# A change to a kernel

A Trainium2 kernel in Tile. Each change is traced through the code before it is run; then its result is given, and at the end why.

## The inputs

From the reference program:

~~~python
D_MODEL = 1024
BATCH = 1
SEQ = 512
DEPTH = 1
N_META = 16
BLOCK = 128
PAD_FRONT = BLOCK - N_META
WINDOW = 128
HEAD_DIM = 64
N_Q_HEADS = D_MODEL // HEAD_DIM
N_KV_HEADS = max(1, N_Q_HEADS // 8)
GQA_GROUP = N_Q_HEADS // N_KV_HEADS
ATT_WIDTH = N_Q_HEADS * HEAD_DIM
KV_WIDTH = N_KV_HEADS * HEAD_DIM
ROPE_THETA = 10000.0
RWKV_HEAD = 64
RWKV_HEADS = D_MODEL // RWKV_HEAD
RWKV_WIDTH = RWKV_HEADS * RWKV_HEAD
LORA_W = max(32, int(round(1.8 * D_MODEL ** 0.5 / 32)) * 32)
LORA_A = max(32, int(round(1.8 * D_MODEL ** 0.5 / 32)) * 32)
LORA_G = max(32, int(round(0.6 * D_MODEL ** 0.8 / 32)) * 32)
RWKV_COLS = 3 * RWKV_WIDTH + LORA_W + LORA_A + LORA_G
GN_EPS = 64e-5
GATE_COLS = 2 * D_MODEL
IN_COLS = ATT_WIDTH + 2 * KV_WIDTH + RWKV_COLS + GATE_COLS
D_FF = int(round(8 * D_MODEL / 3 / 256)) * 256
RMS_EPS = 1e-6
NEG = -1e30
kernel_name = "hybrid_swa_sink_rwkv7_macaron_meta"
_first_inputs = setup_inputs
~~~

The reference program's inputs, by name, type and shape:

~~~text
x: float32 [1, 512, 1024]
meta_tokens: float32 [16, 1024]
norm_ffn1: float32 [1, 1024]
ffn1_w_in: float32 [1, 1024, 5632]
ffn1_w_out: float32 [1, 2816, 1024]
norm_mix: float32 [1, 1024]
w_in: float32 [1, 1024, 6688]
rwkv_mu: float32 [1, 3360]
sinks: float32 [1, 16]
w0: float32 [1, 1024]
w2: float32 [1, 64, 1024]
a0: float32 [1, 1024]
a2: float32 [1, 64, 1024]
g2: float32 [1, 160, 1024]
k_k: float32 [1, 1024]
k_a: float32 [1, 1024]
r_k: float32 [1, 16, 64]
lnx_w: float32 [1, 1024]
lnx_b: float32 [1, 1024]
w_attn_branch: float32 [1, 1024, 1024]
w_rwkv_branch: float32 [1, 1024, 1024]
w_out: float32 [1, 1024, 1024]
norm_ffn2: float32 [1, 1024]
ffn2_w_in: float32 [1, 1024, 5632]
ffn2_w_out: float32 [1, 2816, 1024]
norm_final: float32 [1024]
~~~

## The kernel

This version passes the check below. Parts that the changes do not touch are left out, as marked.

~~~python
from contextlib import ExitStack
import numpy as np
import concourse.bass as bass
import concourse.tile as tile
from concourse import mybir
from concourse._compat import with_exitstack
F32 = mybir.dt.float32
F32R = mybir.dt.float32r
BF16 = mybir.dt.bfloat16
I32 = mybir.dt.int32
AF = mybir.ActivationFunctionType
OP = mybir.AluOpType
AX = mybir.AxisListType
PSUM = bass.MemoryType.PSUM
P = 128
D = 1024
KD = D // P
NMETA = 16
SEQ = 512
# ... lines 20 to 41 stand in the diff
SCW = 17 + NCH * 65
VEC = {}
_o = 0
for _n, _w in (("g1", 8), ("gm", 8), ("g2", 8), ("gf", 8), ("mul", 3), ("muk", 8), ("mur", 8), ("muv", 8), ("w0", 8),
               ("a0", 8), ("kk", 8), ("ka", 8), ("rk", 8), ("lw", 8), ("lb", 8), ("sink", 8)):
    VEC[_n] = _o
    _o += _w
# ... lines 49 to 56 stand in the diff
def win_cols():
    o = 0
    q0, k0, v0 = 0, 1024, 1152
    r0 = 1280
    rk, rv, wd, ad, gd = r0 + 1024, r0 + 2048, r0 + 3072, r0 + 3136, r0 + 3200
# ... lines 62 to 76 left out
class Ctx:
    pass
@with_exitstack
def hybrid_layer(ctx: ExitStack, tc: tile.TileContext, a, phases="all"):
    nc = tc.nc
    g = Ctx()
    const = ctx.enter_context(tc.tile_pool(name="const", bufs=1))
    wp = ctx.enter_context(tc.tile_pool(name="wp", bufs=3))
    vec = const.tile([P, NV], F32, name="vec")
    con = const.tile([P, NCON], F32, name="con")
    mean = const.tile([P, 1], F32, name="mean")
    nc.gpsimd.memset(mean, 1.0 / D)
    up = ctx.enter_context(tc.tile_pool(name="up", bufs=1))
    def V(n, j=0):
        return vec[:, VEC[n] + j:VEC[n] + j + 1]
    def C(n):
# ... lines 93 to 124 stand in the diff
        return [pt[:, 0, :]], [slice(0, 512)], pt[:, 0, :]
    class Norm:
        def __init__(self, n, gain, tmp, operand=True):
            self.n, self.gain, self.tmp = n, gain, tmp
            if operand:
                self.uh = up.tile([P, KD, NT], F32R, name="uh")
                self.ul = up.tile([P, KD, NT], F32R, name="ul")
            self.rstd = up.tile([P, NT], F32, name="rstd")
            self.operand = operand
        def tile(self, k, h, square=True):
            n = self.n
            if self.operand:
                nc.scalar.activation(out=self.uh[:, k, :n], in_=h, func=AF.Identity, scale=V(self.gain, k))
                nc.vector.scalar_tensor_tensor(out=self.ul[:, k, :n], in0=h, scalar=V(self.gain, k), in1=self.uh[:, k, :n].bitcast(F32),
                                               op0=OP.mult, op1=OP.subtract)
            if square:
                self.square(k, h)
        def square(self, k, h):
# ... lines 143 to 146 left out
            else:
                sq = self.tmp.tile([P, NT], F32, name="rms_sq", tag="t")[:, :n]
# ... lines 149 to 165 left out
    def split(x, hi, lo):
        nc.scalar.copy(out=hi, in_=x)
        nc.vector.tensor_tensor(out=lo, in0=x, in1=hi.bitcast(F32), op=OP.subtract)
    def ffn(h, n, nm, w_in, w_out, gain, squares=None):
        with ExitStack() as es:
            big = es.enter_context(tc.tile_pool(name="ffn", bufs=1))
            tmp = es.enter_context(tc.tile_pool(name="ffn_t", bufs=4))
            ps2 = es.enter_context(tc.tile_pool(name="ffn_ps", bufs=3, space=PSUM))
# ... lines 174 to 178 left out
                pg = ps2.tile([P, 2, 512], F32, name="dn")
                og, cuts, vg = outs_of(pg, n)
                dense(og, w_in[j, :, 0], nm.uh, nm.ul, KD, cuts)
                pu = ps2.tile([P, 2, 512], F32, name="dn")
# ... lines 183 to 199 left out
                po = ps2.tile([P, 2, 512], F32, name="dn")
# ... lines 201 to 209 left out
    def rsqrt(pool, x, n, eps, cap=3e38, tag="n", scale=1.0):
        y = pool.tile([P, 16], F32, name=tag + "y")[:, :n]
        t = pool.tile([P, 16], F32, name=tag + "t")[:, :n]
        if eps:
            xs = pool.tile([P, 16], F32, name=tag + "x")[:, :n]
            nc.vector.tensor_scalar(out=xs, in0=x, scalar1=eps, scalar2=None, op0=OP.add)
            x = xs
        nc.vector.tensor_scalar(out=y.bitcast(I32), in0=x.bitcast(I32), scalar1=-0.5, scalar2=1597463007.0, op0=OP.mult, op1=OP.add)
        for c in (-3.0, -12.0, -768.0):
            nc.vector.tensor_mul(out=t, in0=y, in1=x)
            nc.vector.tensor_mul(out=t, in0=t, in1=y)
            nc.vector.scalar_tensor_tensor(out=y, in0=t, scalar=c, in1=y, op0=OP.add, op1=OP.mult)
        nc.vector.tensor_scalar(out=y, in0=y, scalar1=-scale / 8192, scalar2=cap, op0=OP.mult, op1=OP.min)
        return y
    dram = ctx.enter_context(tc.tile_pool(name="dram", bufs=1, space=bass.MemoryType.DRAM))
# ... lines 225 to 228 left out
    REAL = slice(NMETA, NT)
    ident = C("ident")
    LO, HI = slice(0, 64), slice(64, 128)
    HALVES = [slice(0, HT), slice(HT, NT)]
    FULL = [REAL]
    def mixer(nm):
        uh, ul, rstd = nm.uh, nm.ul, nm.rstd
        es = ctx.enter_context(ExitStack())
        cp = es.enter_context(tc.tile_pool(name="mx_c", bufs=1))
        ring = es.enter_context(tc.tile_pool(name="mx_r", bufs=2))
        tp = es.enter_context(tc.tile_pool(name="mx_t", bufs=1))
        sp = es.enter_context(tc.tile_pool(name="mx_s", bufs=2))
        ap = es.enter_context(tc.tile_pool(name="mx_a", bufs=2))
        ps = es.enter_context(tc.tile_pool(name="mx_ps", bufs=2, space=PSUM))
        dsc = es.enter_context(tc.tile_pool(name="mx_d", bufs=2, space=bass.MemoryType.DRAM))
        def bank(tag):
            return ps.tile([P, 512], F32, name="p" + tag, tag=tag, bufs=BANKS[tag])
# ... lines 246 to 263 stand in the diff
        nc.vector.tensor_scalar(out=omka, in0=vec[:, VEC["ka"]:VEC["ka"] + 8], scalar1=-1.0, scalar2=1.0, op0=OP.mult, op1=OP.add)
# ... lines 265 to 276 stand in the diff
            tm = sp.tile([P, NT + 2], F32, name="tm", bufs=1)
            nc.gpsimd.memset(tm[:M, 0:1], 0.0)
            mu = vec[:M, VEC["mul"] + mu_i:VEC["mul"] + mu_i + 1]
            for c, pt in dense_it(src, HALVES, M):
                if pt is None:
                    yield
                    continue
                nc.vector.tensor_mul(out=o[:M, c], in0=rstd[:M, c], in1=pt)
                nc.scalar.activation(out=tm[:M, c.start + 1:c.stop + 1], in_=o[:M, c], func=AF.Identity, scale=mu)
                nc.vector.scalar_tensor_tensor(out=o[:M, c], in0=o[:M, c], scalar=omm[:M, mu_i:mu_i + 1], in1=tm[:M, c],
# ... lines 287 to 301 stand in the diff
            nc.vector.tensor_mul(out=t4, in0=x1, in1=s)
            nc.gpsimd.tensor_sub(out=t1, in0=t1, in1=t2)
            nc.gpsimd.tensor_add(out=t3, in0=t3, in1=t4)
            return t1, t3
        def qkv():
            rc, rs = T("al"), T("sx")
            nc.sync.dma_start(out=rc, in_=a["rc"])
# ... lines 309 to 333 stand in the diff
                for hf in range(2):
                    for c, pt in dense_it(a["win"][T_Q + 2 * gq + hf], FULL):
                        if pt is None:
                            yield
# ... lines 338 to 381 stand in the diff
                                                           scalar=NEG, op0=OP.add, op1=OP.max, accum_out=mx[:, hp:hp + 1])
                        yield
                    sink = vec[:, VEC["sink"] + 4 * kv:VEC["sink"] + 4 * kv + 4]
                    nm = ap.tile([P, 4], F32, name="nm")
                    sm = ap.tile([P, 4], F32, name="sm")
# ... lines 387 to 391 left out
                    for hp in range(4):
                        nc.scalar.activation(out=st[:, hp, :n], in_=st[:, hp, :n], func=AF.Exp, bias=nm[:, hp:hp + 1],
                                             accum_out=rsum[:, hp:hp + 1])
                    nc.vector.tensor_add(out=rsum, in0=rsum, in1=sm)
                    nc.vector.reciprocal(out=rsum, in_=rsum)
                    for hp in range(4):
# ... lines 398 to 419 stand in the diff
            for i in range(2 * KD):
                for c, pt in dense_it(a["win"][T_G + i], FULL):
# ... lines 422 to 509 stand in the diff
            G.g1 = [ring.tile([P, NCH + 1, P], F32, name="g1e", bufs=RB["g1"]), ring.tile([P, NCH + 1, P], F32, name="g1o", bufs=RB["g1"])]
            G.g2 = ring.tile([P, NCH + 1, CH], F32, name="gg2", bufs=RB["g2"])
            G.gy = [ring.tile([P, NCH, CH], F32, name="gye", bufs=RB["gy"]), ring.tile([P, NCH, CH], F32, name="gyo", bufs=RB["gy"])]
            KBT = ring.tile([P, NCH + 1, P], F32, name="kbt", bufs=1)
# ... lines 514 to 516 left out
            for h, U in ((0, LO), (1, HI)):
                g1 = G.g1[h]
# ... lines 519 to 530 left out
            rkk = E1[:, :SEQ]
# ... lines 532 to 539 left out
            for h, U, Vr in ((0, LO, HI), (1, HI, LO)):
                g1, gy = G.g1[h], G.gy[h]
# ... lines 542 to 560 left out
                nc.sync.dma_start(out=G.Ls[17 * h:17 * h + 9].rearrange("c s t -> s c t"), in_=G.g2[u:u + 32, :, 0:32])
                nc.sync.dma_start(out=G.Ls[17 * h + 9:17 * h + 17].rearrange("c s t -> s c t"), in_=G.g2[u + 32:u + 64, 1:, 32:64])
            for x in late:
                mask(*x)
# ... lines 565 to 572 stand in the diff
            nc.gpsimd.memset(G.W[HI, 0, 0, :], 0.0)
            nc.gpsimd.memset(G.W[LO, 0, 1, :], 0.0)
            for c0, n in ((0, 1), (1, 4), (5, 4)):
                pt = bank("s")
# ... lines 577 to 580 left out
                for i in range(n):
                    c = c0 + i
                    t0, m = (0, NMETA) if c == 0 else (NMETA + CH * (c - 1), CH)
# ... lines 584 to 588 left out
        def stage_i(j, G):
            Xs = dsc.tile([34, 33, 32], F32, name="Xs")
            LT = sp.tile([102, 32, 32], F32, name="LT", bufs=1)
            X = sp.tile([102, 11, 32], F32, name="X", bufs=1)
# ... lines 593 to 599 stand in the diff
                nc.vector.tensor_tensor(out=tmp[:, :n, :w], in0=LT[:, c:c + 1, c + 1:32].to_broadcast([102, n, w]),
                                        in1=X[:, :n, c:c + 1].to_broadcast([102, n, w]), op=OP.mult)
                nc.vector.tensor_add(out=X[:, :n, c + 1:32], in0=X[:, :n, c + 1:32], in1=tmp[:, :n, :w])
                if c % 8 == 7:
# ... lines 604 to 606 left out
            G.xt = ring.tile([P, NCH + 1, CH], F32, name="xt", bufs=RB["xt"])
# ... lines 608 to 615 left out
            yield from pause("inv")
            yield from assemble(G)
        def assemble(G):
            x11 = sp.tile([P, NCH, 32], F32, name="x11", bufs=1)
# ... lines 620 to 633 stand in the diff
                    nc.tensor.matmul(pt[u:u + 32, 32 * c:32 * c + 32], w1[u + 32:u + 64, c, :], G.xt[u + 32:u + 64, c + 1, 32:64],
                                     start=True, stop=True)
                nc.scalar.copy(out=G.xt[u:u + 32, 1:, 32:64], in_=pt[u:u + 32, 0:256].rearrange("p (c x) -> p c x", x=32))
            yield
        def stage_b(j, G):
            py = G.py = bank("y")
            nc.tensor.matmul(py, zb, zb[:, 0:1].to_broadcast([1, 512]), start=True, stop=False)
            W = G.W
# ... lines 642 to 645 left out
            for c in range(NCH + 1):
                pz = bank("c")[:, :CH]
                z = sp.tile([P, CH], F32, name="z")
                for h, U, Vr in heads:
                    K = Vr if c == 0 else slice(0, P)
# ... lines 651 to 665 left out
                if c < NCH:
# ... lines 667 to 669 left out
                    for h, U, Vr in heads:
                        if c == 0:
                            nc.vector.tensor_scalar(out=W[U, 1, h, :], in0=pS[U], scalar1=G.f[U, 0:1], scalar2=None, op0=OP.mult)
                        else:
                            nc.vector.scalar_tensor_tensor(out=W[U, c + 1, h, :], in0=pS[U], scalar=G.f[U, c:c + 1], in1=sf[U],
                                                           op0=OP.mult, op1=OP.add)
                for h, U, Vr in heads:
                    if c > 0:
                        nc.tensor.matmul(yout(c, h), G.gy[h][:, c - 1, :], W[:, c, h, :], start=False, stop=(c >= NCH - 1 and h == 1))
# ... lines 679 to 684 stand in the diff
            s1, s2 = sp.tile([P, 8], F32, name="gs1"), sp.tile([P, 8], F32, name="gs2")
            for q, gr in enumerate(grp):
                nc.scalar.activation(out=ys[:, gr], in_=py[:, gr], func=AF.Copy, accum_out=s1[:, q:q + 1])
            nc.vector.tensor_scalar(out=s1, in0=s1, scalar1=-1.0 / CH, scalar2=None, op0=OP.mult)
# ... lines 689 to 693 left out
            for q, gr in enumerate(grp):
                nc.vector.tensor_scalar(out=yn[:, gr], in0=ys[:, gr], scalar1=s1[:, q:q + 1], scalar2=rv[:, q:q + 1], op0=OP.add,
                                        op1=OP.mult)
            yield
            pt = bank("t")
# ... lines 699 to 705 stand in the diff
            nc.sync.dma_start(out=gb, in_=a["g2b"][:, P * j:P * j + P])
            pt = bank("t")
            nc.tensor.matmul(pt, ga, sg1[:, REAL], start=True, stop=False)
            nc.tensor.matmul(pt, gb, sg2[:, REAL], start=False, stop=True)
# ... lines 710 to 763 stand in the diff
        hp = es.enter_context(tc.tile_pool(name="hp", bufs=1))
        h = hp.tile([P, KD, NT], F32, name="h")
        t0 = es.enter_context(tc.tile_pool(name="t0", bufs=2))
        nm = Norm(NT, "gm" if phases == "mix" else "g1", t0)
        for k in range(KD):
# ... lines 769 to 775 left out
        else:
            for k in range(KD):
                nm.square(k, h[:, k, :])
            with tc.tile_pool(name="mx0", bufs=2, space=PSUM) as p:
# ... lines 780 to 785 left out
    with ExitStack() as es:
        hp = es.enter_context(tc.tile_pool(name="hp3", bufs=1))
        h = hp.tile([P, KD, SEQ], F32, name="h")
        nc.sync.dma_start(out=h, in_=hD[:, :, REAL])
        with ExitStack() as e2:
            bp = e2.enter_context(tc.tile_pool(name="br", bufs=1))
            tp = e2.enter_context(tc.tile_pool(name="br_t", bufs=8))
            ps2 = e2.enter_context(tc.tile_pool(name="br_ps", bufs=4, space=PSUM))
            xh, xl = [], []
            for p in (bp, up, bp):
                xh.append(p.tile([P, KD, NT], F32R, name="uh")[:, :, :SEQ] if p is up else p.tile([P, KD, SEQ], F32R, name="xh%d" % len(xh)))
                xl.append(p.tile([P, KD, NT], F32R, name="ul")[:, :, :SEQ] if p is up else p.tile([P, KD, SEQ], F32R, name="xl%d" % len(xl)))
# ... lines 798 to 806 left out
                    pt = ps2.tile([P, 2, 512], F32, name="dn")
# ... lines 808 to 816 left out
                pt = ps2.tile([P, 2, 512], F32, name="dn")
# ... lines 818 to 833 left out
def constants():
    c = np.zeros((P, NCON), np.float32)
    def put(n, x):
        c[:x.shape[0], CON[n]:CON[n] + x.shape[1]] = x
    put("ident", np.eye(P, dtype=np.float32))
    i = np.arange(P)[:, None] % CH
    jj = np.arange(192)[None, :]
    win = np.where((jj > i) & (jj <= 128 + i), 0.0, 8 * NEG).astype(np.float32)
    z = np.zeros((P, NMETA), np.float32)
# ... lines 843 to 859 stand in the diff
    ang = np.arange(NT, dtype=np.float32)[None, :] * inv[:, None]
    return np.tile(np.cos(ang), (4, 1)).astype(np.float32), np.tile(np.sin(ang), (4, 1)).astype(np.float32)
def prepare(x, meta_tokens, norm_ffn1, ffn1_w_in, ffn1_w_out, norm_mix, w_in, rwkv_mu, sinks, w0, w2, a0, a2, g2, k_k, k_a,
            r_k, lnx_w, lnx_b, w_attn_branch, w_rwkv_branch, w_out, norm_ffn2, ffn2_w_in, ffn2_w_out, norm_final):
# ... lines 864 to 873 left out
    mu = rwkv_mu[0]
    for n, y in (("g1", norm_ffn1), ("gm", norm_mix), ("g2", norm_ffn2), ("gf", norm_final), ("mul", mu[3072:]),
                 ("muk", mu[1024:2048]), ("mur", mu[:1024]), ("muv", mu[2048:3072]), ("w0", w0), ("a0", a0), ("kk", k_k),
                 ("ka", k_a), ("rk", r_k), ("lw", lnx_w), ("lb", lnx_b)):
# ... lines 878 to 884 stand in the diff
        d[f"w{n}in"] = np.ascontiguousarray(np.stack([t[:KF], t[KF:]], 2))
        d[f"w{n}out"] = pack_w(wo[0])
# ... lines 887 to 893 stand in the diff
        d[n] = pack_w(w[0])
    return d
def kernel(**inputs):
    import concourse.bacc as bacc
# ... lines 898 to 909 left out
~~~

## The check

Each version is built for the chip and then run in the instruction-level simulator with its race detector on. The run must end, and the outputs must be finite and agree with the reference within bounds. A version can fail by a data race, a semaphore race, a deadlock, NaN or inf, wrong values, a read of memory that it has not written, or a refusal by the build. The simulator fills memory that was never written with NaN and refuses most reads of bytes that still belong to an earlier tile. Tile gives a tile its slot at its first write; tiles of one tag take their slots in the order in which the code first writes them, while other ready work may be reordered; a deadlock over slots is found when the kernel is built.

## Change 1, to the kernel above

~~~diff
--- before.py
+++ after.py
@@ -20,22 +20,23 @@
 NT = NMETA + SEQ
 HT = NT // 2
 DFF = 2816
+KW = 4
 KF = DFF // P
 NJ = 8
 CH = 64
 NCH = SEQ // CH
 NEG = -1e30
-TBUFS = {"k": 2, "r": 2, "v": 2, "sx": 2, "al": 2}
+TBUFS = {"k": 2, "r": 2, "v": 2, "sx": 2, "al": 2, "E2": 2, "kn": 2}
 BANKS = {"dn": 2, "att": 1, "s": 2, "c": 1, "t": 1, "y": 1}
-STEP = 8
-WBUFS = (3, 2, 2)
-RB = {"g1": 3, "gy": 2, "g2": 2, "W": 2, "kb": 2, "xt": 2, "bv": 2}
+ORDER = "lkdsnrve"
+WBUFS = (3, 4, 4)
+RB = {"g1": 3, "gy": 2, "g2": 2, "W": 2, "kb": 2, "xt": 2}
 COUNTS = []
-PAUSE = {"sq": 1, "rn": 1, "el": 1, "inv": 1, "x11": 1, "w1": 1}
-WEIGHT = {"stage_a1": 1, "stage_p": 1, "stage_i": 1, "stage_b": 1, "stage_t": 1, "att": 1}
-ATT = (-1, 7)
-GATES = {7: 16}
-PRIO = {'stage_b': 200}
+PAUSE = {"sq": 1, "rn": 1, "el": 1, "inv": 1}
+PLAN = {"qkv": (-4, 1), "stage_a1": (-3, 1.03), "stage_p": (-1.89, 1), "stage_i": (-1, 0.946), "stage_b": (-0.145, 0.532),
+        "stage_t": (1, 0.557), "att": (-1.146, 0.897), "gate": (6.897, 0.128)}
+STEPS = {"qkv": 30, "stage_a1": 19, "stage_p": 12, "stage_i": 9, "stage_b": 27, "stage_t": 5, "att": 12, "gate": 2}
+GATE = 0.247
 S_DECAY = float(np.exp(np.float32(-0.5)))
 GN_EPS = 64e-5
 RMS_EPS = 1e-6
@@ -49,8 +50,7 @@
 NV = _o
 CON, CONW = {}, {}
 _o = 0
-for _n, _w in (("ident", 128), ("am", 208), ("bones", 128),
-               ("scan", SCW), ("xinit", 352)):
+for _n, _w in (("ident", 128), ("am", 208), ("bones", 128)):
     CON[_n], CONW[_n] = _o, _w
     _o += _w
 NCON = _o
@@ -93,32 +93,28 @@
         return con[:, CON[n]:CON[n] + CONW[n]]
     def half(ap):
         return ap.rearrange("p (h t) -> p h t", h=2)
-    def load_w(src, K, M=P, eng=None):
-        hi = wp.tile([P, KD, P], F32R, name="whi", bufs=WBUFS[1])
-        lo = wp.tile([P, KD, P], F32R, name="wlo", bufs=WBUFS[2])
-        for k in range(0, K, KD // 2):
-            n = min(KD // 2, K - k)
-            raw = wp.tile([P, KD // 2, P], F32, name="raw", bufs=WBUFS[0])[:, :n, :M]
-            c = slice(k, k + n)
-            nc.sync.dma_start(out=raw, in_=src[:, c, :])
-            nc.scalar.copy(out=hi[:, c, :M], in_=raw)
-            (eng or nc.vector).tensor_tensor(out=lo[:, c, :M], in0=raw, in1=hi[:, c, :M].bitcast(F32), op=OP.subtract)
+    def load_w(src, n, M=P, eng=None):
+        hi = wp.tile([P, KW, P], F32R, name="whi", bufs=WBUFS[1])[:, :n, :M]
+        lo = wp.tile([P, KW, P], F32R, name="wlo", bufs=WBUFS[2])[:, :n, :M]
+        raw = wp.tile([P, KW, P], F32, name="raw", bufs=WBUFS[0])[:, :n, :M]
+        nc.sync.dma_start(out=raw, in_=src)
+        nc.scalar.copy(out=hi, in_=raw)
+        (eng or nc.vector).tensor_tensor(out=lo, in0=raw, in1=hi.bitcast(F32), op=OP.subtract)
         return hi, lo
     ready = []
     def preload(src):
-        ready.append(load_w(src, KD))
+        ready.extend(load_w(src[:, k:k + KW, :], KW) for k in range(0, KD, KW))
+    def products(o, hi, lo, xh, xl, c, k, last):
+        nc.tensor.matmul(o, hi, xh[:, k, c], start=(k == 0), stop=False)
+        nc.tensor.matmul(o, hi, xl[:, k, c], start=False, stop=False)
+        nc.tensor.matmul(o, lo, xh[:, k, c], start=False, stop=last)
     def dense(outs, src, xh, xl, K, cuts, M=P):
-        done = 0
-        while done < K:
-            n = min(KD, K - done)
-            hi, lo = ready.pop() if ready else load_w(src[:, done:done + n, :], n, M)
+        for k0 in range(0, K, KW):
+            n = min(KW, K - k0)
+            hi, lo = ready.pop(0) if ready else load_w(src[:, k0:k0 + n, :], n, M)
             for o, c in zip(outs, cuts):
                 for k in range(n):
-                    kk = done + k
-                    nc.tensor.matmul(o, hi[:, k, :M], xh[:, kk, c], start=(kk == 0), stop=False)
-                    nc.tensor.matmul(o, hi[:, k, :M], xl[:, kk, c], start=False, stop=False)
-                    nc.tensor.matmul(o, lo[:, k, :M], xh[:, kk, c], start=False, stop=(kk == K - 1))
-            done += n
+                    products(o, hi[:, k, :], lo[:, k, :], xh, xl, c, k0 + k, k0 + k == K - 1)
     def outs_of(pt, n):
         if n == NT:
             return [pt[:, 0, :HT], pt[:, 1, :HT]], [slice(0, HT), slice(HT, NT)], pt[:, :, :HT]
@@ -246,18 +242,23 @@
         def T(tag, n=NT):
             return tp.tile([P, SCW], F32, name="t" + tag, bufs=TBUFS.get(tag, 1))[:, :n]
         def dense_it(src, cuts, M=P):
-            hi, lo = load_w(src, KD, M, nc.gpsimd)
+            w = []
             for c in cuts:
                 pt = bank("dn")[:M, :c.stop - c.start]
-                for k in range(KD):
-                    nc.tensor.matmul(pt, hi[:, k, :M], uh[:, k, c], start=(k == 0), stop=False)
-                    nc.tensor.matmul(pt, hi[:, k, :M], ul[:, k, c], start=False, stop=False)
-                    nc.tensor.matmul(pt, lo[:, k, :M], uh[:, k, c], start=False, stop=(k == KD - 1))
-                    if k % STEP == STEP - 1 and k < KD - 1:
+                for q in range(KD // KW):
+                    if len(w) == q:
+                        w.append(load_w(src[:, KW * q:KW * q + KW, :], KW, M, nc.gpsimd))
+                    for k in range(KW):
+                        products(pt, w[q][0][:, k, :], w[q][1][:, k, :], uh, ul, c, KW * q + k, KW * q + k == KD - 1)
+                    if KW * q + KW < KD:
                         yield None, None
                 yield c, pt
         zb = cp.tile([1, P], BF16, name="zb")
         nc.gpsimd.memset(zb, 0.0)
+        keep = cp.tile([P, SCW], BF16, name="keep")
+        nc.gpsimd.memset(keep, 1.0)
+        nc.gpsimd.memset(keep[:, 0:1], 0.0)
+        nc.gpsimd.memset(keep[:, 17:SCW:65], 0.0)
         omm = cp.tile([P, 27], F32, name="omm")
         nc.vector.tensor_scalar(out=omm, in0=vec[:, VEC["mul"]:VEC["mul"] + 27], scalar1=-1.0, scalar2=1.0, op0=OP.mult, op1=OP.add)
         omka = cp.tile([P, 8], F32, name="omka")
@@ -265,12 +266,14 @@
         hw0 = cp.tile([P, 16], F32, name="hw0")
         nc.vector.tensor_scalar(out=hw0, in0=vec[:, VEC["w0"]:VEC["w0"] + 16], scalar1=0.5, scalar2=None, op0=OP.mult)
         ind1 = con[:, CON["bones"]:CON["bones"] + P:CH]
-        lwa = cp.tile([P, NT], F32, name="lwa")
+        xw = cp.tile([P, NT], F32R, name="xw")
+        xa = cp.tile([P, NT], F32R, name="xa")
         sg1 = cp.tile([P, NT], F32, name="sg1")
         sg2 = cp.tile([32, NT], F32, name="sg2")
-        kD = dram.tile([P, NT], F32, name="kD")
-        vD = dram.tile([P, NT], F32, name="vD")
-        qD = dram.tile([NCH, P, 512], F32, name="qD")
+        kD = dram.tile([2, CH, NT], F32, name="kD")
+        vD = dram.tile([NT, P], F32, name="vD")
+        qD = dram.tile([NCH, 2, CH, 512], F32, name="qD")
+        bD = dram.tile([NJ, P, SEQ], F32, name="bD")
         def affine(x, out=None):
             nc.gpsimd.tensor_scalar(out=x if out is None else out, in0=x, scalar1=0.5, scalar2=0.5, op0=OP.mult, op1=OP.add)
         def project(src, mu_i, o, M=P):
@@ -287,15 +290,20 @@
                                                op0=OP.mult, op1=OP.add)
                 yield
         def loras():
+            lwa = T("kn")
             yield from project(a["win"][T_LORA], 0, lwa)
-            nc.scalar.activation(out=lwa[0:64], in_=lwa[0:64], func=AF.Tanh)
+            nc.scalar.activation(out=lwa[LO], in_=lwa[LO], func=AF.Tanh)
+            for x, R, S in ((xw, LO, HI), (xa, HI, LO)):
+                nc.scalar.copy(out=x[R], in_=lwa[R])
+                nc.vector.tensor_tensor(out=x[S], in0=lwa[R], in1=x[R].bitcast(F32), op=OP.subtract)
             yield from project(a["win"][T_LORA + 1], 1, sg1)
             yield from project(a["wgd"], 2, sg2, M=32)
             for t in (sg1, sg2):
                 nc.scalar.activation(out=t, in_=t, func=AF.Tanh, scale=0.5)
                 affine(t)
         def rotate(x1, x2, c, s, rows, n):
-            t1, t2, t3, t4 = (T(q)[:rows, :n] for q in ("yx", "ys", "E2", "gs"))
+            t1, t2 = (T(q)[:rows, :n] for q in ("ys", "gs"))
+            t3, t4 = (ap.tile([P, 512], F32, name="ld")[:rows, :n] for _ in range(2))
             nc.vector.tensor_mul(out=t1, in0=x1, in1=c)
             nc.vector.tensor_mul(out=t2, in0=x2, in1=s)
             nc.vector.tensor_mul(out=t3, in0=x2, in1=c)
@@ -309,25 +317,33 @@
             nc.sync.dma_start(out=rs, in_=a["rs"])
             nc.vector.tensor_mul(out=rc, in0=rc, in1=rstd)
             nc.vector.tensor_mul(out=rs, in0=rs, in1=rstd)
+            vf = T("E2")
             for c, pt in dense_it(a["win"][T_VQ], HALVES):
                 if pt is None:
                     yield
                     continue
-                t = T("gs", HT)
-                nc.vector.tensor_mul(out=t, in0=rstd[:, c], in1=pt)
-                nc.sync.dma_start(out=vD[:, c], in_=t)
+                nc.vector.tensor_mul(out=vf[:, c], in0=rstd[:, c], in1=pt)
+                yield
+            for t0, n in ((0, 4), (512, 1)):
+                m = min(P, NT - t0)
+                pt = bank("att")
+                for q in range(n):
+                    nc.tensor.transpose(out=pt[:m, P * q:P * q + P], in_=vf[:, t0 + P * q:t0 + P * q + m], identity=ident)
+                vt = ap.tile([P, 512], F32, name="ld")
+                nc.scalar.copy(out=vt[:m, :P * n], in_=pt[:m, :P * n])
+                nc.sync.dma_start(out=vD[t0:t0 + m * n].rearrange("(q t) d -> t q d", q=n),
+                                  in_=vt[:m, :P * n].rearrange("t (q d) -> t q d", d=P))
                 yield
             for c, pt in dense_it(a["win"][T_KQ], HALVES):
                 if pt is None:
                     yield
                     continue
-                x1, x2 = T("cs", HT)[0:64], T("sq", HT)[0:64]
+                x1, x2 = T("E2", HT)[0:64], T("E2", HT)[0:64]
                 nc.scalar.copy(out=x1, in_=pt[0:64])
                 nc.scalar.copy(out=x2, in_=pt[64:128])
-                o1, o2 = rotate(x1, x2, rc[0:64, c], rs[0:64, c], 64, HT)
-                for kv in range(2):
-                    nc.sync.dma_start(out=kD[64 * kv:64 * kv + 32, c], in_=o1[32 * kv:32 * kv + 32])
-                    nc.sync.dma_start(out=kD[64 * kv + 32:64 * kv + 64, c], in_=o2[32 * kv:32 * kv + 32])
+                for o, x in enumerate(rotate(x1, x2, rc[0:64, c], rs[0:64, c], 64, HT)):
+                    for kv in range(2):
+                        nc.sync.dma_start(out=kD[kv, 32 * o:32 * o + 32, c], in_=x[32 * kv:32 * kv + 32])
                 yield
             for gq in range(4):
                 pq = []
@@ -338,44 +354,52 @@
                             continue
                         pq.append(pt)
                         yield
-                o1, o2 = rotate(pq[0], pq[1], rc[:, REAL], rs[:, REAL], P, SEQ)
-                kv = gq // 2
-                for hh in range(4):
-                    hd = 4 * (gq % 2) + hh
-                    for o, r0 in ((o1, 64 * kv), (o2, 64 * kv + 32)):
-                        nc.sync.dma_start(out=qD[:, r0:r0 + 32, CH * hd:CH * hd + CH].rearrange("b p t -> p b t"),
-                                          in_=o[32 * hh:32 * hh + 32].rearrange("p (b t) -> p b t", b=NCH))
+                for o, x in enumerate(rotate(pq[0], pq[1], rc[:, REAL], rs[:, REAL], P, SEQ)):
+                    for hh in range(4):
+                        hd = 4 * (gq % 2) + hh
+                        nc.sync.dma_start(out=qD[:, gq // 2, 32 * o:32 * o + 32, CH * hd:CH * hd + CH].rearrange("b p t -> p b t"),
+                                          in_=x[32 * hh:32 * hh + 32].rearrange("p (b t) -> p b t", b=NCH))
                 yield
         def attend():
             for b in range(NCH):
                 n = min(NMETA + CH * (b + 1), 208)
-                qb = ap.tile([P, 512], F32, name="qb", bufs=1)
-                nc.sync.dma_start(out=qb, in_=qD[b])
-                kx = ap.tile([P, 208], F32, name="kx", bufs=1)
-                vx = ap.tile([P, 208], F32, name="vx", bufs=1)
-                for F, X in ((kD, kx), (vD, vx)):
-                    w = NT - SEQ + CH * (b + 1)
-                    nc.sync.dma_start(out=X[:, 0:n - NMETA], in_=F[:, w - (n - NMETA):w])
-                    nc.sync.dma_start(out=X[:, n - NMETA:n], in_=F[:, 0:NMETA])
-                parts = [(0, min(n, P))] + ([(P, n)] if n > P else [])
-                vt = ap.tile([P, 2, P], F32, name="vt", bufs=1)
-                pt = bank("att")
+                nw, w0 = n - NMETA, NMETA + CH * (b + 1) - (n - NMETA)
+                parts = [(0, n)] if n <= P else [(0, n // 2), (n // 2, n)]
+                am = C("am")[:, 208 - n:]
+                vr = ap.tile([P, 512], F32, name="ld").rearrange("k (q v d) -> k q v d", q=4, v=2)
+                vt = ap.tile([P, 2, 2, 2, CH], F32R, name="vt", bufs=1)
                 for q, (k0, k1) in enumerate(parts):
-                    nc.tensor.transpose(out=pt[:k1 - k0, P * q:P * q + P], in_=vx[:, k0:k1], identity=ident)
-                for q, (k0, k1) in enumerate(parts):
-                    nc.scalar.copy(out=vt[:k1 - k0, q, :], in_=pt[:k1 - k0, P * q:P * q + P])
-                yield
-                am = C("am")[:, 208 - n:]
+                    m = min(k1, nw) - k0
+                    src = vD.rearrange("t (v d) -> t v d", v=2)
+                    nc.sync.dma_start(out=vr[:m, q], in_=src[w0 + k0:w0 + k0 + m])
+                    if k0 + m < k1:
+                        nc.sync.dma_start(out=vr[m:k1 - k0, q], in_=src[0:NMETA])
+                np_, m = len(parts), parts[0][1]
+                nc.scalar.copy(out=vt[:m, :np_, :, 0, :], in_=vr[:m, :np_])
+                nc.vector.tensor_tensor(out=vt[:m, :np_, :, 1, :], in0=vr[:m, :np_], in1=vt[:m, :np_, :, 0, :].bitcast(F32), op=OP.subtract)
                 for kv in range(2):
-                    rows = slice(64 * kv, 64 * kv + 64)
+                    qr = ap.tile([P, 512], F32, name="ld")
+                    kr = ap.tile([P, 512], F32, name="ld")[:, :n]
+                    for R in (LO, HI):
+                        nc.sync.dma_start(out=qr[R], in_=qD[b, kv])
+                        nc.sync.dma_start(out=kr[R, 0:nw], in_=kD[kv, :, w0:w0 + nw])
+                        nc.sync.dma_start(out=kr[R, nw:n], in_=kD[kv, :, 0:NMETA])
+                    qs = ap.tile([P, 512], F32R, name="qs", bufs=1)
+                    kx = ap.tile([P, 2, 208], F32R, name="kx", bufs=1)
+                    nc.scalar.copy(out=qs, in_=qr)
+                    nc.gpsimd.tensor_tensor(out=qs[HI], in0=qr[HI], in1=qs[HI].bitcast(F32), op=OP.subtract)
+                    nc.scalar.copy(out=kx[:, 0, :n], in_=kr)
+                    nc.gpsimd.tensor_tensor(out=kx[:, 1, :n], in0=kr, in1=kx[:, 0, :n].bitcast(F32), op=OP.subtract)
+                    yield
                     st = ap.tile([P, 4, 208], F32, name="st", bufs=1)
                     mx = ap.tile([P, 4], F32, name="mx")
                     for i in range(2):
                         pt = bank("att")
                         for k in range(2):
                             hp = 2 * i + k
-                            nc.tensor.matmul(pt[:, 208 * k:208 * k + n], qb[rows, P * hp:P * hp + P], kx[rows, :n],
-                                             start=True, stop=True)
+                            for hl in range(2):
+                                nc.tensor.matmul(pt[:, 208 * k:208 * k + n], qs[:, P * hp:P * hp + P], kx[:, hl, :n], start=(hl == 0),
+                                                 stop=(hl == 1))
                         for k in range(2):
                             hp = 2 * i + k
                             nc.vector.tensor_tensor_reduce(out=st[:, hp, :n], in0=pt[:, 208 * k:208 * k + n], in1=am, scale=0.125,
@@ -398,22 +422,24 @@
                         nc.vector.tensor_scalar(out=st[:, hp, :n], in0=st[:, hp, :n], scalar1=rsum[:, hp:hp + 1], scalar2=None,
                                                 op0=OP.mult)
                     yield
-                    pTs = []
+                    po = bank("t")
                     for q, (k0, k1) in enumerate(parts):
+                        m = k1 - k0
                         pt = bank("att")
                         for hp in range(4):
-                            nc.tensor.transpose(out=pt[:k1 - k0, P * hp:P * hp + P], in_=st[:, hp, k0:k1], identity=ident)
-                        pT = ap.tile([P, 512], F32, name="pT")
-                        nc.scalar.copy(out=pT[:k1 - k0], in_=pt[:k1 - k0])
-                        pTs.append(pT)
-                    yield
-                    po = bank("att")
-                    for q, (k0, k1) in enumerate(parts):
-                        nc.tensor.matmul(po[0:64], vt[:k1 - k0, q, rows], pTs[q][:k1 - k0], start=(q == 0), stop=(q == len(parts) - 1))
-                    ov = po[0:64].rearrange("d (p h t) -> d p h t", p=4, h=2)
+                            nc.tensor.transpose(out=pt[:m, P * hp:P * hp + P], in_=st[:, hp, k0:k1], identity=ident)
+                        ph, pl = (ap.tile([P, 512], F32R, name=x, bufs=1) for x in ("ph", "pl"))
+                        split(pt[:m], ph[:m], pl[:m])
+                        w = vt[:m, q, kv].rearrange("k l d -> k (l d)")
+                        nc.tensor.matmul(po, w, ph[:m], start=(q == 0), stop=False)
+                        nc.tensor.matmul(po, w, pl[:m], start=False, stop=(q == len(parts) - 1))
+                        yield
+                    lo = ap.tile([P, 512], F32, name="ld")[0:64]
+                    nc.scalar.copy(out=lo, in_=po[HI])
                     ao = ap.tile([P, 4, CH], F32, name="ao", bufs=1)
                     for hh in range(2):
-                        nc.scalar.copy(out=ao[64 * hh:64 * hh + 64], in_=ov[:, :, hh, :])
+                        v = lambda x: x.rearrange("d (p h t) -> d p h t", p=4, h=2)[:, :, hh, :]
+                        nc.vector.tensor_add(out=ao[64 * hh:64 * hh + 64], in0=v(po[LO]), in1=v(lo))
                     nc.sync.dma_start(out=aD[:, 4 * kv:4 * kv + 4, CH * b:CH * b + CH], in_=ao)
                     yield
         def gates():
@@ -422,88 +448,102 @@
                     if pt is None:
                         yield
                         continue
-                    t = T(("cs", "sq", "kn", "E2")[i % 4], SEQ)
+                    t = T(("k", "ys", "kn", "E2")[i % 4], SEQ)
                     nc.vector.tensor_mul(out=t, in0=rstd[:, c], in1=pt)
                     nc.scalar.activation(out=t, in_=t, func=AF.Tanh, scale=0.5)
                     affine(t)
                     nc.sync.dma_start(out=gD[i], in_=t)
                     yield
-        def expand(y, nb, out, n=P):
-            yx = T("yx", P * nb)
-            nc.scalar.copy(out=yx.rearrange("p (b t) -> p b t", t=CH), in_=y[:, :2 * nb].unsqueeze(2).to_broadcast([P, 2 * nb, CH]))
-            for b in range(nb):
-                nc.tensor.matmul(out[:, P * b:P * b + n], yx[:, P * b:P * b + P], ident[:, P - n:], start=True, stop=True)
         def pause(n):
             for _ in range(PAUSE[n]):
                 yield
         def chunks(x):
             return x.rearrange("p (c t) -> p c t", t=CH)
         def stage_a1(j, G):
-            G.k, G.r, G.v, G.sx, G.al = T("k"), T("r"), T("v"), T("sx", SCW), T("al")
+            parts = {"k": a1_k, "r": a1_r, "v": a1_v, "l": a1_lora, "s": a1_sums, "n": a1_norm, "d": a1_decay, "e": a1_end}
+            for p in ORDER:
+                yield from parts[p](j, G)
+        def a1_k(j, G):
+            G.k = T("k")
             yield from project(a["win"][T_KRV + 3 * j], 3 + j, G.k)
+        def a1_r(j, G):
+            G.r = T("r")
             yield from project(a["win"][T_KRV + 3 * j + 1], 11 + j, G.r)
+        def a1_v(j, G):
+            G.v = T("v")
             yield from project(a["win"][T_KRV + 3 * j + 2], 19 + j, G.v)
-            w = sp.tile([P, P], F32, name="wa2", bufs=1)
-            nc.sync.dma_start(out=w, in_=a["wa2"][:, P * j:P * j + P])
-            sx = G.sx
+        def a1_lora(j, G):
+            sx, al = G.sx, G.al = T("sx", SCW), T("al")
+            w = sp.tile([P, 2, P], F32, name="wa2", bufs=1)
+            wh = sp.tile([P, 2, P], F32R, name="wa2h", bufs=1)
+            wl = sp.tile([P, 2, P], F32R, name="wa2l", bufs=1)
+            nc.sync.dma_start(out=w, in_=a["wa2"][:, :, P * j:P * j + P])
+            nc.scalar.copy(out=wh, in_=w)
+            nc.vector.tensor_tensor(out=wl, in0=w, in1=wh.bitcast(F32), op=OP.subtract)
             sxr = sx[:, 17:].rearrange("p (c x) -> p c x", x=65)
             nc.gpsimd.memset(sx[:, 0:1], 0.0)
             nc.gpsimd.memset(sx[:, 17:SCW:65], 0.0)
             for q, c in enumerate((slice(0, NMETA + 256), slice(NMETA + 256, NT))):
                 m = NMETA * (1 - q)
                 pt = bank("dn")[:, :c.stop - c.start]
-                nc.tensor.matmul(pt, w[LO], lwa[LO, c], start=True, stop=True)
+                nc.tensor.matmul(pt, wh[:, 0, :], xw[:, c], start=True, stop=False)
+                nc.tensor.matmul(pt, wl[:, 0, :], xw[:, c], start=False, stop=True)
                 act = lambda o, i: nc.scalar.activation(out=o, in_=i, func=AF.Tanh, scale=0.5, bias=hw0[:, j:j + 1])
                 if m:
                     act(sx[:, 1:17], pt[:, :m])
                 act(sxr[:, 4 * q:4 * q + 4, 1:65], chunks(pt[:, m:]))
+            affine(sx[:, 1:17])
+            affine(sxr[:, :, 1:65])
             yield
             for c in HALVES:
                 pt = bank("dn")[:, :HT]
-                nc.tensor.matmul(pt, w[HI], lwa[HI, c], start=True, stop=True)
-                nc.scalar.activation(out=G.al[:, c], in_=pt, func=AF.Tanh, scale=0.5, bias=hw0[:, 8 + j:9 + j])
-            affine(sx[:, 1:17])
-            affine(sxr[:, :, 1:65])
-            affine(G.al)
-            yield
-            yield from stage_n(j, G)
-        def stage_n(j, G):
-            k, sx, al = G.k, G.sx, G.al
-            sq = T("sq")
-            nc.scalar.activation(out=sq, in_=k, func=AF.Square, scale=V("kk", j))
+                nc.tensor.matmul(pt, wh[:, 1, :], xa[:, c], start=True, stop=False)
+                nc.tensor.matmul(pt, wl[:, 1, :], xa[:, c], start=False, stop=True)
+                nc.scalar.activation(out=al[:, c], in_=pt, func=AF.Tanh, scale=0.5, bias=hw0[:, 8 + j:9 + j])
+            affine(al)
+            yield
+        def a1_sums(j, G):
+            kn = G.kn = T("kn")
+            nc.scalar.activation(out=kn, in_=G.k, func=AF.Square, scale=V("kk", j))
             yield from pause("sq")
             pt = bank("s")
             for b in range(5):
                 s0 = min(P * b, NT - P)
-                nc.tensor.matmul(pt[:, 2 * b:2 * b + 2], sq[:, s0:s0 + P], ind1, start=True, stop=True)
-            rn = rsqrt(sp, pt[:, 0:10], 10, 0.0, 1e12)
+                nc.tensor.matmul(pt[:, 2 * b:2 * b + 2], kn[:, s0:s0 + P], ind1, start=True, stop=True)
+            G.rn = rsqrt(sp, pt[:, 0:10], 10, 0.0, 1e12)
             yield from pause("rn")
-            cs = T("cs", SCW)
-            nc.vector.tensor_tensor_scan(out=cs, data0=C("scan"), data1=sx, initial=0.0, op0=OP.mult, op1=OP.add)
+        def a1_norm(j, G):
+            pt = bank("s")
+            nc.tensor.transpose(out=pt[0:10, 0:P], in_=G.rn, identity=ident)
+            rw = sp.tile([10, P], F32, name="rw")
+            nc.scalar.copy(out=rw, in_=pt[0:10, 0:P])
+            rnD = dsc.tile([2, NT], F32, name="rnD")
+            nc.sync.dma_start(out=rnD[:, 0:512].rearrange("h (b t) -> b h t", t=P), in_=rw[0:8])
+            nc.sync.dma_start(out=rnD[:, 512:NT], in_=rw[8:10, P - NT + 512:P])
+            for h in range(2):
+                nc.sync.dma_start(out=G.kn[CH * h:CH * h + CH], in_=rnD[h:h + 1, :].to_broadcast([CH, NT]))
+            yield
+        def a1_decay(j, G):
+            cs, sx = T("E2", SCW), G.sx
+            nc.vector.tensor_tensor_scan(out=cs, data0=keep, data1=sx, initial=0.0, op0=OP.mult, op1=OP.add)
             csr = cs[:, 17:].rearrange("p (c x) -> p c x", x=65)
             cm = sp.tile([P, 8], F32, name="cm")
             fx = sp.tile([P, 8], F32, name="fx")
             nc.vector.tensor_copy(out=cm, in_=csr[:, :, 32])
             nc.vector.tensor_tensor(out=csr, in0=csr, in1=cm.unsqueeze(2).to_broadcast([P, 8, 65]), op=OP.subtract)
             nc.vector.tensor_tensor(out=fx, in0=cs[:, 16:16 + 65 * 7 + 1:65], in1=cm, op=OP.add)
-            G.f = ring.tile([P, 8], F32, name="f")
+            G.f = ring.tile([P, 8], F32, name="f", bufs=3)
             nc.scalar.activation(out=G.f, in_=fx, func=AF.Exp, scale=-S_DECAY)
-            E1, E2 = G.E1, G.E2 = sx, T("E2", SCW)
-            nc.scalar.activation(out=E1, in_=cs, func=AF.Exp, scale=-S_DECAY)
-            nc.scalar.activation(out=E2, in_=cs, func=AF.Exp, scale=S_DECAY)
-            yield
-            t2, k2 = sq, k
-            nc.scalar.activation(out=t2, in_=al, func=AF.Identity, scale=V("ka", j), bias=omka[:, j:j + 1])
-            kn = G.kn = T("kn")
-            pe = bank("s")
-            expand(rn, 4, pe)
-            nc.vector.scalar_tensor_tensor(out=kn[:, :512], in0=k[:, :512], scalar=V("kk", j), in1=pe, op0=OP.mult, op1=OP.mult)
-            pe = bank("s")
-            expand(rn[:, 8:10], 1, pe, NT - 512)
-            nc.vector.scalar_tensor_tensor(out=kn[:, 512:], in0=k[:, 512:], scalar=V("kk", j), in1=pe[:, 0:NT - 512],
-                                           op0=OP.mult, op1=OP.mult)
-            nc.vector.tensor_mul(out=k2, in0=k, in1=t2)
-            nc.gpsimd.tensor_mul(out=al, in0=kn, in1=al)
+            G.E1, G.E2 = sx, cs
+            nc.scalar.activation(out=sx, in_=cs, func=AF.Exp, scale=-S_DECAY)
+            nc.scalar.activation(out=cs, in_=cs, func=AF.Exp, scale=S_DECAY)
+            yield
+        def a1_end(j, G):
+            t2 = sp.tile([P, NT + 2], F32, name="tm", bufs=1)[:, :NT]
+            nc.scalar.activation(out=t2, in_=G.al, func=AF.Identity, scale=V("ka", j), bias=omka[:, j:j + 1])
+            nc.vector.scalar_tensor_tensor(out=G.kn, in0=G.k, scalar=V("kk", j), in1=G.kn, op0=OP.mult, op1=OP.mult)
+            nc.vector.tensor_mul(out=G.k, in0=G.k, in1=t2)
+            nc.gpsimd.tensor_mul(out=G.al, in0=G.kn, in1=G.al)
             yield
         def stage_p(j, G):
             r, v, k2, kn, bb, E1, E2 = G.r, G.v, G.k, G.kn, G.al, G.E1, G.E2
@@ -565,8 +605,8 @@
             yield
             pb = bank("s")
             nc.tensor.matmul(pb, C("bones"), rkk, start=True, stop=True)
-            G.bv = ring.tile([P, SEQ], F32, name="bv", bufs=RB["bv"])
-            nc.vector.tensor_mul(out=G.bv, in0=v[:, REAL], in1=pb)
+            nc.vector.tensor_mul(out=rkk, in0=v[:, REAL], in1=pb)
+            nc.sync.dma_start(out=bD[j], in_=rkk)
             yield
             G.W = ring.tile([P, NCH + 1, 2, CH], F32, name="W", bufs=RB["W"])
             G.kb = ring.tile([P, NCH + 1, P], F32, name="kb", bufs=RB["kb"])
@@ -593,7 +633,7 @@
             tmp = sp.tile([102, 11, 32], F32, name="xtmp", bufs=1)
             for q in range(3):
                 nc.sync.dma_start(out=LT[34 * q:34 * q + 34], in_=G.Ls)
-            nc.gpsimd.tensor_copy(out=X, in_=con[0:102, CON["xinit"]:CON["xinit"] + 352].rearrange("p (i s) -> p i s", s=32))
+            nc.sync.dma_start(out=X, in_=a["xinit"])
             yield
             for c in range(31):
                 n, w = c // 3 + 1, 31 - c
@@ -620,14 +660,14 @@
             w1 = sp.tile([P, NCH, 32], F32, name="w1", bufs=1)
             for u in (0, 64):
                 nc.vector.transpose(out=x11[u:u + 32], in_=G.xt[u:u + 32, 1:, 0:32])
-            yield from pause("x11")
+            yield
             pt = bank("t")
             for u in (0, 64):
                 for c in range(NCH):
                     nc.tensor.matmul(pt[u + 32:u + 64, 32 * c:32 * c + 32], G.g2[u:u + 32, c + 1, 32:64], x11[u:u + 32, c, :],
                                      start=True, stop=True)
                 nc.scalar.copy(out=w1[u + 32:u + 64], in_=pt[u + 32:u + 64, 0:256].rearrange("p (c x) -> p c x", x=32))
-            yield from pause("w1")
+            yield
             pt = bank("t")
             for u in (0, 64):
                 for c in range(NCH):
@@ -679,6 +719,8 @@
                 yield
         def stage_t(j, G):
             py = G.py
+            bv = T("bv", SEQ)
+            nc.sync.dma_start(out=bv, in_=bD[j])
             ys, yn = T("ys", SEQ), T("gs", SEQ)
             yc = ys
             grp = [slice(CH * q, CH * q + CH) for q in range(8)]
@@ -699,7 +741,7 @@
             for b in range(4):
                 nc.tensor.transpose(out=pt[:, P * b:P * b + P], in_=yn[:, P * b:P * b + P], identity=ident)
             nc.scalar.activation(out=yc, in_=pt, func=AF.Identity, scale=V("lw", j), bias=V("lb", j))
-            nc.gpsimd.tensor_add(out=yc, in0=yc, in1=G.bv)
+            nc.gpsimd.tensor_add(out=yc, in0=yc, in1=bv)
             yield
             ga, gb = sp.tile([P, P], F32, name="ga", bufs=1), sp.tile([32, P], F32, name="gb", bufs=1)
             nc.sync.dma_start(out=ga, in_=a["g2a"][:, P * j:P * j + P])
@@ -710,54 +752,49 @@
             nc.vector.tensor_mul(out=ys, in0=yc, in1=pt)
             nc.sync.dma_start(out=rD[j], in_=ys)
             yield
-        def merge(gens):
-            live = [[gen, 0, n] for gen, n in gens]
-            while live:
-                live.sort(key=lambda x: x[1] / x[2])
-                x = live[0]
+        def run(tasks):
+            left = [[t0, t0, span / n, gen, dep] for t0, span, n, gen, dep in tasks]
+            done = set()
+            while left:
+                x = min((x for x in left if x[4] is None or x[4] in done), key=lambda x: x[0])
                 try:
-                    pr = PRIO.get(x[0].__name__, 0)
-                    if pr:
-                        with tc.high_priority(offset=pr):
-                            next(x[0])
-                    else:
-                        next(x[0])
-                    x[1] += 1
+                    next(x[3])
+                    x[0] += x[2]
                 except StopIteration:
-                    COUNTS.append((x[0].__name__, x[1]))
-                    live.remove(x)
-        def gate_part(n):
-            yield from first(gate, n)
-        def att_part(n):
-            yield from first(att, n)
-        def first(gen, n):
+                    done.add(x[3])
+                    left.remove(x)
+        def counted(gen):
+            n = 0
+            for _ in gen:
+                n += 1
+                yield
+            COUNTS.append((gen.__name__, n))
+        def part(gen, n):
             for _ in range(n):
                 if next(gen, "end") == "end":
                     return
                 yield
-        NA1, NP, NI, NB, NT_, NATT, NQ = 6 + 6 * KD // STEP, 13, 9, 27, 6, 88, 4 + 12 * KD // STEP
         for _ in loras():
             pass
-        att, gate = attend(), gates()
-        G = [Ctx() for _ in range(NJ + 3)]
-        merge([(stage_a1(0, G[0]), NA1), (qkv(), NQ)])
-        for j in range(-2, NJ + 1):
-            g = []
-            for stage, i, n in ((stage_t, j - 1, NT_), (stage_b, j, NB), (stage_i, j + 1, NI), (stage_p, j + 2, NP),
-                                (stage_a1, j + 3, NA1)):
-                if 0 <= i < NJ:
-                    g.append((stage(i, G[i]), n * WEIGHT[stage.__name__]))
-            if ATT[0] <= j < ATT[1]:
-                n = -(-NATT // (ATT[1] - ATT[0]))
-                g.append((att_part(n), n * WEIGHT["att"]))
-            n = GATES.get(j, 0)
-            if n:
-                g.append((gate_part(n * KD // STEP), n * KD // STEP))
-            merge(g)
-        for _ in att:
-            raise AssertionError("attention is left over")
-        for _ in gate:
-            pass
+        G = [Ctx() for _ in range(NJ)]
+        tasks = []
+        def add(name, pos, gen, dep=None):
+            off, span = PLAN[name]
+            gen = counted(gen)
+            tasks.append((pos + off, span, STEPS[name], gen, dep))
+            return gen
+        qk = add("qkv", 0, qkv())
+        for j in range(NJ):
+            g = None
+            for stage in (stage_a1, stage_p, stage_i, stage_b, stage_t):
+                g = add(stage.__name__, j, stage(j, G[j]), g)
+        att, gate, last = attend(), gates(), qk
+        for b in range(NCH):
+            last = add("att", b, part(att, 12), last)
+        last = None
+        for i in range(16):
+            last = add("gate", GATE * i, part(gate, 2), last)
+        run(tasks)
         es.close()
     nc.scalar.dma_start(out=vec, in_=a["vec"])
     with ExitStack() as es:
@@ -843,17 +880,12 @@
     put("am", np.concatenate([win, z], 1))
     b = (np.arange(P)[:, None] // CH == np.arange(P)[None, :] // CH).astype(np.float32)
     put("bones", b)
-    sc = np.ones((P, SCW), np.float32)
-    sc[:, 0] = 0
-    sc[:, 17::65] = 0
-    put("scan", sc)
     x = np.zeros((102, 11, 32), np.float32)
     for gcol in range(3):
         for ii in range(11):
             if 3 * ii + gcol < 32:
                 x[34 * gcol:34 * gcol + 34, ii, 3 * ii + gcol] = 1
-    put("xinit", x.reshape(102, 352))
-    return c
+    return c, x
 def rope_tables():
     half = 32
     inv = (np.float32(10000.0) ** (-np.arange(half, dtype=np.float32) / np.float32(half))).astype(np.float32)
@@ -878,7 +910,7 @@
         col(n, y)
     v[:, VEC["sink"]:VEC["sink"] + 8] = np.repeat(sinks[0].reshape(8, 2).T, CH, 0)
     d["vec"] = v
-    d["con"] = constants()
+    d["con"], d["xinit"] = constants()
     d["rc"], d["rs"] = rope_tables()
     for n, wi, wo in (("1", ffn1_w_in, ffn1_w_out), ("2", ffn2_w_in, ffn2_w_out)):
         t = pack_w(wi[0])
@@ -887,7 +919,7 @@
     tiles, extra = win_cols()
     d["win"] = pack_w(w_in[0], tiles)
     d["wgd"] = np.ascontiguousarray(w_in[0][:, extra].reshape(KD, P, 32).transpose(1, 0, 2))
-    d["wa2"] = np.concatenate([w2[0], a2[0]], 0)
+    d["wa2"] = np.stack([np.concatenate([w[0], w[0]], 0) for w in (w2, a2)], 1)
     d["g2a"] = np.ascontiguousarray(g2[0][:P])
     d["g2b"] = np.ascontiguousarray(g2[0][P:])
     for n, w in (("wa", w_attn_branch), ("wr", w_rwkv_branch), ("wo", w_out)):
~~~

### Trace

1. The hunks, in diff order.
 - Header: adds `KW = 4`, gives tags `E2` and `kn` two slots, sets `WBUFS = (3, 4, 4)`, drops `bv` from `RB`, and adds `ORDER`, `PLAN`, `STEPS`, `GATE`. `con` loses `scan` and `xinit`.
 - `load_w`, `preload`, `dense`, `products`: weights move in pieces of four K tiles.
 - `dense_it`: two pieces, one yield between them. New bf16 `keep`. `xw` and `xa` replace `lwa`. DRAM tiles `kD`, `vD`, `qD` are reshaped and `bD` is added.
 - `loras`, `rotate`, `qkv`: split operands, tag `ld`, values transposed into `vD`.
 - `attend`: F32R split operands, `po` moved to bank `t`, new yields.
 - `gates`: other tags.
 - `stage_a1`: cut into parts; norms broadcast through DRAM `rnD`.
 - `stage_p`/`stage_t`: `bv` goes through `bD`. `stage_i`: `xinit` by DMA.
 - `merge` becomes `run` with `part`, `counted`, `add`. Host data changes to match.

2. Weight pieces. `whi` was 2 slots of 8·128·4 = 4096 bytes and is now 4 of 2048, the same 8192; `wlo` likewise. For K = 22, `k0` runs 0, 4, …, 20 and the last `n` is 2. `stop` falls at `k0 + k == 21`. One preload gives two entries, taken by `pop(0)` in K order. `dense_it` holds two pieces, so two generators fit at once. This holds.

3. Loras. For `xw`, the rounded value is in `LO` and the residual in `HI`; both subtract inputs start at partition R, so they share a quadrant. Host `wa2` is [128, 2, 1024] with each matrix stacked twice, so `wh` and `wl` multiply rounded value plus residual. Both halves of `xw` and `xa` are written before the matmuls. Closed.

4. Values. `vf` is filled by both cuts (264 columns each). The transposes take tokens 0..511 as four blocks, then m = 16 at 512, and `vD` gets all 528 rows. Are `vr` rows read unwritten in `attend`? b = 0: n = 80, nw = 64, one part, 64 rows plus 16. b = 1: n = 144, parts of 72: 72, then 56 + 16. b = 2: n = 208, parts of 104: 104, then 88 + 16. `w0` is 16 in each. Every row is covered, and the parts have equal length, so `m = parts[0][1]` serves both.

5. Scores. `qr` and `kr` hold both halves; `qs[HI]` becomes the residual and `kx` holds rounded and residual keys. Two matmuls of 128 rows form the product. The order window then meta agrees with `am`. `po` has M = 128 from `(l d)`: rounded values in `LO`, residual in `HI`. `lo` brings `HI` to partition 0, so the add has one PSUM input, as the Trainium skill's PSUM page requires. Arithmetic closes.

6. Bank `t` has one slot and `po` lives across yields. Could `assemble` or `stage_t` form a cycle with it? Their `t` tiles are filled and read without anything from attention, and the rest of `po` needs only `att`, `ph`, `pl`, `ld`, `ao`. `ld` has two slots: `vr` is consumed before `qr` and `kr` are both needed, and those are consumed before `lo`. No cycle is visible.

7. Norms. Row 2b + h of the transposed `rn` matches `b h t` in order; the last block starts at 400, so columns 112..127 are tokens 512..527. The destination is [4, 2, 128] against a source [8, 128]: equal elements in equal order, but whether the builder takes unequal ranks is not shown. The Trainium skill does not say. `kn` is then multiplied by `k` and `kk` in `a1_end`, after the broadcast.

8. Stage order. `ORDER` runs l, k, d, s, n, r, v, e: `sx` before d, `k` before s, all before e. Yields: 2 + 4 + 1 + 2 + 1 + 4 + 4 + 1 = 19, agreeing with `STEPS`. `qkv`: 4 + 2 + 4 + 20 = 30, agreeing. `f` of stage j+3 is first written at call 6, j + 0.325, close to the last use of `f` of j; three slots only delay it, as `stage_b` does not need the newer `f`.

9. Gates. `FULL` gives one mid yield and one end yield, 2 per i, 32 in total; `part(gate, 2)` sixteen times is 32. This agrees, and all gates run.

10. Attention count. Does `part(att, 12)` eight times exhaust `attend()`? First the old form: one yield per b plus, per kv, 2 (loop over i) + 1 + 1 + 1 = 5, so 11 per b and 88 in all, agreeing with the old `NATT` of 88. Hence the left-out lines hold no yield.
 The new form per kv: 1 after `kx`, 2 in the loop over i, 1 after normalisation, one per part, since `yield` stands inside `for q, (k0, k1) in enumerate(parts)`, and 1 after the `aD` DMA. With one part that is 6; with two it is 7. So b = 0 gives 12 and b = 1..7 give 14 each: 12 + 98 = 110.

11. What the calls cover. `for _ in range(n): if next(gen, "end") == "end"` advances the shared `att` 12 times per part, 96 in all. After b = 0 the count is 12; after b = 1, 26; after b = 6, 12 + 6·14 = 96. Call 96 stops at the last yield of b = 6. Nothing calls `att` again: the old `for _ in att: raise AssertionError("attention is left over")` is gone, and `run(tasks)` ends when its tasks end. The counted wrapper only counts.

12. Consequence. `nc.sync.dma_start(out=aD[:, 4 * kv:4 * kv + 4, CH * b:CH * b + CH], in_=ao)` is never issued for b = 7, so columns 448..511 of `aD` are unwritten for all heads. No other printed line writes `aD`. The branch stage works over `SEQ` = 512 columns, although its `aD` read is in left-out lines. Such a read gets never-written DRAM, filled with NaN, on every schedule.

13. Forecast. The unequal DMA ranks in step 7 are an unresolved risk; the skipped attention block of step 11 is certain from counting. The run is expected to fail by reading the part of `aD` that was never written, with NaN as the visible form if that read is let through.

Verdict before the run: it reads memory that it has not written, or goes out of bounds (chance of passing: 7 in 100).

### Result

The version produced NaN or inf.

~~~text
NonfiniteError: aD_71 has 8192 nan elements, 12.5%
~~~

## Trying a fix

Steps 10 to 12 found this fault. One `[P, SEQ]` slice of `aD` holds 65536 elements; 8192 is 128 rows by the 64 columns of b = 7, or 12.5%. The eight `part(att, 12)` calls must supply at least 110 advances. Fourteen each gives 112; the printed gate count already closes.

~~~diff
--- before.py
+++ after.py
@@ -36,5 +36,5 @@
 PLAN = {"qkv": (-4, 1), "stage_a1": (-3, 1.03), "stage_p": (-1.89, 1), "stage_i": (-1, 0.946), "stage_b": (-0.145, 0.532),
         "stage_t": (1, 0.557), "att": (-1.146, 0.897), "gate": (6.897, 0.128)}
-STEPS = {"qkv": 30, "stage_a1": 19, "stage_p": 12, "stage_i": 9, "stage_b": 27, "stage_t": 5, "att": 12, "gate": 2}
+STEPS = {"qkv": 30, "stage_a1": 19, "stage_p": 12, "stage_i": 9, "stage_b": 27, "stage_t": 5, "att": 14, "gate": 2}
 GATE = 0.247
 S_DECAY = float(np.exp(np.float32(-0.5)))
@@ -791,5 +791,5 @@
         att, gate, last = attend(), gates(), qk
         for b in range(NCH):
-            last = add("att", b, part(att, 12), last)
+            last = add("att", b, part(att, 14), last)
         last = None
         for i in range(16):
~~~

The 112 advances exceed the 110 yields, so both `aD` stores of b = 7 are issued before the branch stage reads. No tile grows, and the 32 gate advances still match. The new interleaving moves tags `t`, `att` and `ld` against other stages, which could expose a slot deadlock, and the NaN hid the final values. Both risks look modest, as the earlier build completed and the attention arithmetic closes. Chance of passing: 87 in 100.

The patched version passed the check.

The passing run confirms that attention finishes under 112 advances and that no second fault shows in the simulator; the patched version was not run on a chip. The patch cures the fault and gives up no part of the change. The `STEPS` entry only respaces the calls within each slice and was not tested alone. A check for leftover work after `run(tasks)` is still missing. That the branch stage reads `aD` rests on left-out lines.

## Why change 1 failed

The deciding rule comes from the code: a generator issues only the work that its callers advance it to, and `run(tasks)` ends when the slices end, whether or not `attend()` has finished. Before the change, `raise AssertionError("attention is left over")` protected these lines. A chip would be harmed too: the program lacks block 7, so the last 64 tokens take whatever that DRAM holds.

The trace in hindsight. The cause was right; the named form was not quite. Steps 10 and 11 decided it and recount exactly. The verdict named a read of memory not written or an access out of bounds; the run reported NaN, the form that step 13 gave for a read that is let through, so step 13 itself holds. Step 12 rested on left-out lines for the read of `aD`; the message confirms NaN there. Step 7's doubt about unequal DMA ranks is settled for build and simulator, since the patched version keeps those `rnD` lines and passes. Its pass also bears out step 6 for the interleaving that was built.

To carry over. When a change adds or moves a yield in a generator that fixed-count slices drive, recount its yields for the shortest and longest trips against the total calls, above all if the check for leftover work is removed too.
